# A change to a kernel

A Trainium2 kernel in raw Bass. Each change is traced through the code before it is run; then its result is given, and at the end why.

## The inputs

From the reference program:

~~~python
D_MODEL = 1024
BATCH = 1
SEQ = 4096
DEPTH = 1
DEC_BATCH = 8
DEC_SEQ = 16
PAST_LEN = 1024
CHUNK = 64
SSD_WIDTH = D_MODEL // 2
SSD_HEAD_DIM = 64
SSD_HEADS = SSD_WIDTH // SSD_HEAD_DIM
SSD_GROUPS = 2
SSD_HEADS_PER_GROUP = SSD_HEADS // SSD_GROUPS
SSD_STATE = 128
CONV_WIDTH = 4
CONV_DIM = SSD_WIDTH + 2 * SSD_GROUPS * SSD_STATE
GMLP_WIDTH = D_MODEL - SSD_WIDTH
GMLP_GROUPS = 8
GMLP_GROUP_DIM = GMLP_WIDTH // GMLP_GROUPS
GMLP_CHUNK = 128
IN_PROJ = SSD_WIDTH + CONV_DIM + SSD_HEADS + 2 * GMLP_WIDTH
N_EXPERT_GROUPS = 4
EXPERTS_PER_GROUP = 8
N_EXPERTS = N_EXPERT_GROUPS * EXPERTS_PER_GROUP
TOP_K_IN_GROUP = 2
D_EXPERT = 256
MOE_BLOCK = 128
EPS = 1e-6
kernel_name = "hybrid_ssd_gmlp_hmoe_stream_step"
~~~

The reference program's inputs, by name, type and shape:

~~~text
x_prompt: float32 [1, 4096, 1024]
x_sample: float32 [8, 16, 1024]
cache_conv: float32 [1, 8, 3, 1024]
state_ssm: float32 [1, 8, 8, 64, 128]
norm1_g: float32 [1, 1024]
w_in: float32 [1, 1024, 2568]
conv_w: float32 [1, 4, 1024]
conv_b: float32 [1, 1024]
dt_bias: float32 [1, 8]
a_log: float32 [1, 8]
d_skip: float32 [1, 8]
ssm_norm_g: float32 [1, 512]
ln_v_g: float32 [1, 512]
ln_v_b: float32 [1, 512]
w_spatial: float32 [1, 8, 128, 128]
b_spatial: float32 [1, 8, 128]
w_out: float32 [1, 1024, 1024]
norm2_g: float32 [1, 1024]
w_router_group: float32 [1, 1024, 4]
b_router_group: float32 [1, 4]
w_router_expert: float32 [1, 1024, 32]
b_router_expert: float32 [1, 32]
w_gate: float32 [1, 32, 1024, 256]
w_up: float32 [1, 32, 1024, 256]
w_down: float32 [1, 32, 256, 1024]
final_norm_g: float32 [1024]
~~~

## The kernel

This version passes the check below. Parts that the changes do not touch are left out, as marked.

~~~python
from contextlib import ExitStack
import concourse.bass as bass
from concourse import mybir
F32 = mybir.dt.float32
I32 = mybir.dt.int32
U32 = mybir.dt.uint32
ALU = mybir.AluOpType
ACT = mybir.ActivationFunctionType
AX = mybir.AxisListType
P = 128
D = 1024
KD = D // P
SEQ = 4096
NP = SEQ // P
NT = NP + 1
T = NT * P
SB, SL = 8, 16
# ... lines 18 to 25 left out
NG, EG = 4, 8
NE = NG * EG
DE = 256
NR = NG + NE
# ... lines 30 to 35 left out
NBLK = 2 * T // P + NE
EPS = 1e-6
ARTANH = (2.000000007681758, 0.6666632164140268, 0.40024595229739224, 0.27965157758356346, 0.28157778304302755)
BIG = 1e30
class Steps:
    def __init__(self, eng, sem, fence=lambda n, k: None):
        self.eng, self.sem, self.base, self.n, self.fence = eng, sem, 0, 0, fence
    def inc(self, ins):
        self.n += 1
        ins.then_inc(self.sem, 1)
    def wait(self):
        self.eng.wait_ge(self.sem, self.base + self.n)
        self.fence(self.base, 0)
    def link(self, ins):
        self.inc(ins)
        self.wait()
    def loop_begin(self, per_turn):
        self.before, self.per_turn = self.base + self.n, per_turn
    def loop_at(self, turn):
        self.base, self.n = turn * self.per_turn + self.before, 0
    def loop_end(self, turns):
        assert self.n == self.per_turn, (self.n, self.per_turn)
        self.base, self.n = self.before + turns * self.per_turn, 0
def after(eng, sem, n):
    if isinstance(n, int) and n <= 0:
        return
    eng.wait_ge(sem, n)
DVE_TURN, POOL_TURN = 102, 32
def build(nc, x_prompt, x_sample, cache_conv, state_ssm, norm1_g, w_in, conv_w, conv_b, dt_bias, a_log,
# ... lines 65 to 68 left out
    with ctx:
        def sb(name, shape, dt=F32):
            return ctx.enter_context(nc.sbuf_tensor(name, shape, dt))
        def ps(name, shape):
            return ctx.enter_context(nc.psum_tensor(name, shape, F32))
        def sem(name):
            return ctx.enter_context(nc.semaphore(name))
        x2_d = nc.dram_tensor("x2_rows", [T, D], F32).ap()
        h2_d = nc.dram_tensor("h2_rows", [T, D], F32).ap()
        ys_d = nc.dram_tensor("expert_rows", [NBLK * P, D], F32).ap()
        slot_d = nc.dram_tensor("slot_tokens", [NE * T, 1], I32).ap()
        ARENA = KD * INP
        arena = sb("arena", [P, ARENA])
        w_in_sb = arena[:, :].rearrange("p (k n) -> p k n", k=KD)
        w_out_sb = sb("w_out_sb", [P, KD, D])
        ident = sb("ident", [P, P])
# ... lines 85 to 88 left out
        ones = sb("ones", [P, P])
        row_s = sb("row_s", [P, SB])
        iota_g = sb("iota_g", [P, NG])
        iota_e = sb("iota_e", [P, NE])
        neg_half = sb("neg_half", [P, 2])
# ... lines 94 to 99 left out
        aneg_b = sb("aneg_b", [P, H])
        rb_b = sb("rb_b", [P, NR])
# ... lines 102 to 108 stand in the diff
        hT = [sb(f"hT{u}", [P, KD, P]) for u in range(2)]
        xbc = sb("xbc", [P, CD])
# ... lines 111 to 123 left out
        tmp = sb("tmp", [P, W])
        ycat = sb("ycat", [P, D])
# ... lines 126 to 132 stand in the diff
        e_in = sb("e_in", [P, 3 * H])
        e_out = sb("e_out", [P, 3 * H])
        bn6 = sb("bn6", [P, 6])
        mv = sb("mv", [P, 2])
        sq = sb("sq", [P, 4])
        rs = sb("rs", [P, 8])
        lgs = sb("lgs", [P, NR])
        rt = sb("rt", [P, 16])
        gex = sb("gex", [P, NG + 1])
        gexo = sb("gexo", [P, NG + 1])
        eqt = sb("eqt", [P, NE])
        em = sb("em", [P, NE])
        oh = sb("oh", [P, 3, NE])
        rk = sb("rk", [P, NE])
        carry = sb("carry", [P, NE])
# ... lines 148 to 159 stand in the diff
        SS = ps("SS", [P, 2, 512])
        YB = ps("YB", [P, 512])
        MB = ps("MB", [P, 512])
        dt_p, acs_p, tot_p = MB[:, 0:H], MB[:, H:2 * H], MB[:, 2 * H:3 * H]
# ... lines 164 to 170 stand in the diff
            dt_done dt_read lg_read cb_read rank_read dtneg_ready dtexp_ready dtrec_ready dt_ready trid_ready acs_done bcast_done
# ... lines 172 to 183 stand in the diff
        win_loaded = [sem(f"win_loaded{k}") for k in range(2)]
        const_loaded, ws_loaded, wout_loaded = sem("const_loaded"), sem("ws_loaded"), sem("wout_loaded")
        slots_zeroed, scattered = sem("slots_zeroed"), sem("scattered")
# ... lines 187 to 200 stand in the diff
        x2_tiles = x2_d.rearrange("(t p) d -> t p d", p=P)
        h2_tiles = h2_d.rearrange("(t p) d -> t p d", p=P)
        ys_tiles = ys_d.rearrange("(t p) d -> t p d", p=P)
        def at_tile(tiles, t):
            if isinstance(t, int):
                return tiles[t, :, :]
            return tiles[bass.ds(t, 1), :, :].rearrange("a p d -> (a p) d")
# ... lines 208 to 211 left out
        used = [0]
        def take(n):
            used[0] += n
            assert used[0] <= ARENA, used[0]
            return arena[:, used[0] - n:used[0]]
# ... lines 217 to 223 left out
        xT_s = take(CB * SB * (SL + CW - 1)).rearrange("p (b q l) -> p b q l", b=CB, q=SB)
        cache_sb = take(CD)
        adt_e = take(W)
        st_dec = take(4 * SB)
# ... lines 228 to 244 stand in the diff
            return ap.rearrange("p a b -> p (a b)")
        class Turn:
# ... lines 247 to 253 left out
        def over_tiles(eng, turn, steps=None, per_turn=0):
            turn(Turn(0, 0))
            turn(Turn(0, 1))
            last = NP // 2 - 2
# ... lines 258 to 268 left out
        def transpose8(pe, src, waits, done):
# ... lines 270 to 277 left out
        def project(pe, u, out, col, n, done, waits):
# ... lines 279 to 283 left out
        def pe_turn(pe, tn):
# ... lines 285 to 291 left out
            before = (lambda b: [("xT_out", 3 + b)]) if tn.first else \
# ... lines 293 to 443 left out
            nc.tensor.transpose(MB[:, 0:NROW], rows[0:NROW, :], ident[0:NROW, 0:NROW]).then_inc(s["cols_full"], 1)
# ... lines 445 to 591 left out
        V = nc.vector
# ... lines 593 to 596 left out
        def dve_turn(dve, st, tn):
# ... lines 598 to 610 left out
            for w in range(CW - 1, -1, -1):
                for c in range(CB):
                    if tn.sample:
                        src, dst = xT_s[:, c, :, w:w + SL], xc[:, c, :].rearrange("p (q l) -> p q l", q=SB)
                    else:
                        src, dst = xT[:, c, w:w + P], xc[:, c, :]
                    if w == CW - 1:
                        ins = V.tensor_scalar(dst, src, tap[:, w, c:c + 1], cols[:, R_CBIAS + c:R_CBIAS + c + 1], ALU.mult, ALU.add)
                    else:
                        ins = V.scalar_tensor_tensor(out=dst, in0=src, scalar=tap[:, w, c:c + 1], in1=dst, op0=ALU.mult, op1=ALU.add)
# ... lines 621 to 640 left out
            for g in range(G):
                ins = V.tensor_tensor(dec[:, half(g), :], dec[:, half(g), :],
# ... lines 643 to 687 left out
                V.tensor_tensor(x_res[u][:, c], x_res[u][:, c], PB[b][:, :], ALU.add).then_inc(s["x2_half"], 1)
# ... lines 689 to 750 left out
            V.tensor_tensor(carry[:, :], carry[:, :], cnt_p, ALU.add).then_inc(s["rank_read"], 1)
# ... lines 752 to 768 left out
        def dve_sample_masks(dve, st):
# ... lines 770 to 775 left out
            for g in range(G):
                ins = V.tensor_tensor(bmask[:, g, :, :],
# ... lines 778 to 789 left out
                V.tensor_tensor(o, o, SS[:, 1, :].rearrange("p (q n) -> p q n", q=4), ALU.add).then_inc(s["smp_new"], 1)
# ... lines 791 to 800 left out
            V.tensor_copy(cols[:, :], MB[:, 0:NROW]).then_inc(s["cols_out"], 1)
# ... lines 802 to 819 left out
        def fence(n, k):
            if not isinstance(n, int):
                nc.gpsimd.tensor_tensor(spare[:, k:k + 1], neg_half[:, 0:1], neg_half[:, 0:1], ALU.mult)
# ... lines 823 to 825 left out
        def pool_turn(pool, st, tn):
# ... lines 827 to 845 left out
            if isinstance(i, int) and i == NP - 1:
                pool.wait_ge(s["dt_done"], NT)
                nc.gpsimd.memset(ws_nat[:, :, :], 0.0).then_inc(s["smp_zero"], 1)
            pool.wait_ge(s["x2sq_ready"], i + 1)
            fence(i, 1)
            root(pool, st, rs[:, 1:2], sq[:, 1:2], 1.0 / D, 1).then_inc(s["x2r_ready"], 1)
        def pool_v(pool, st, t):
            pool.wait_ge(s["bn_ready"], t + 1)
            fence(t, 1)
            root(pool, st, rs[:, 4:5], mv[:, 1:2], 1.0, 1).then_inc(s["vr_ready"], 1)
# ... lines 856 to 875 left out
        def pool_scatter(pool, i):
# ... lines 877 to 880 left out
            for k in range(2):
                nc.gpsimd.indirect_dma_start(out=slot_d[:, :], out_offset=bass.IndirectOffsetOnAxis(ap=slots[:, k:k + 1], axis=0),
                                             in_=slots[:, 2:3], in_offset=None).then_inc(scattered, 16)
        def pool_phase1(pool):
            g = nc.gpsimd
            st = Steps(pool, pool_step, fence)
# ... lines 887 to 893 stand in the diff
            st.link(g.memset(slot_zero[:], 0))
            select(ident[:], ident[:], ALU.not_equal, 1.0, 0, [[-1, P]], 1)
            select(tri[:], ones[:], ALU.is_ge, 0.0, 0, [[1, P]], -1)
# ... lines 897 to 900 left out
            select(q_of, ones[:].rearrange("p (q l) -> p q l", q=SB), ALU.is_ge, 0.0, 0, [[-SL, SB], [0, SL]], 1)
            select(q_of, q_of, ALU.is_ge, 0.0, SL - 1, [[SL, SB], [0, SL]], -1)
# ... lines 903 to 913 stand in the diff
                if t == 1:
                    pool.wait_ge(s["x_scaled"], 1)
                root(pool, st, rs[:, 0:1], sq[:, 0:1], 1.0 / D, 1).then_inc(s["xr_ready"], 1)
# ... lines 917 to 920 left out
        def sp_turn(sp, tn):
            i, j, u = tn.i, tn.j, tn.u
            v = 1 - u
            if tn.next3:
                sp.wait_ge(s["xT_full"], 2 * (i + 2))
                sp.dma_start(x_in[v][:, :], input_tile(i + 3)).then_inc(x_loaded[v], 16)
            if tn.prev:
                sp.wait_ge(s["h2_ready"], i)
                sp.dma_start(at_tile(x2_tiles, i - 1), x_res[v][:, :]).then_inc(x2_stored, 16)
                sp.dma_start(at_tile(h2_tiles, i - 1), h2[:, :]).then_inc(h2_stored, 16)
# ... lines 931 to 936 stand in the diff
                sp.wait_ge(s["dt_done"], NT)
                sp.dma_start(cache_sb[0:SB * (CW - 1), :], cache_conv.rearrange("a q l c -> (a q l) c")).then_inc(smp_cache_loaded, 16)
# ... lines 939 to 943 left out
            if tn.sample:
                sp.wait_ge(s["xbc1_out"], NT)
                for k in range(CW - 1):
                    sp.dma_start(conv_sample[0, :, k, :], xbc[SL - CW + 1 + k::SL, :]).then_inc(convs_stored, 16)
                sp.wait_ge(s["v_ready"], NT)
                sp.dma_start(gmlp_v_sample.rearrange("a q l c -> (a q l) c"), gv[:, :]).then_inc(vs_stored, 16)
            if tn.end:
                sp.wait_ge(s["smp_new"], 8)
                sp.dma_start(ssm_sample.rearrange("a q (b h) d n -> (h d) (a q) b n", b=4), st_old).then_inc(ssm_stored, 16)
                sp.wait_ge(s["stateT_out"], 1)
                sp.dma_start(ssm_prompt.rearrange("a q (b h) d n -> (h d) (a q b) n", b=4),
                             tmp[:, :].rearrange("p (b n) -> p b n", b=4)).then_inc(ssm_stored, 16)
        def sp_phase1(sp):
            for u in range(2):
                sp.dma_start(x_in[u][:, :], input_tile(u)).then_inc(x_loaded[u], 16)
            def row(dst, src):
                sp.dma_start(dst, src).then_inc(const_loaded, 16)
                count[0] += 1
            count = [0]
# ... lines 963 to 983 left out
            sp.dma_start(x_res[0][:, :], input_tile(0)).then_inc(res_loaded[0], 16)
            sp.dma_start(w_out_sb[:, :, :], w_out[0, :, :].rearrange("(k p) n -> p k n", p=P)).then_inc(wout_loaded, 16)
            sp.wait_ge(s["xT_full"], 2)
            sp.dma_start(x_in[0][:, :], input_tile(2)).then_inc(x_loaded[0], 16)
            sp.wait_ge(s["consts"], 1)
            for k in range(8):
                sp.dma_start(slot_d.rearrange("(c p n) a -> c p (n a)", c=8, p=P)[k, :, :], slot_zero[:, :]).then_inc(slots_zeroed, 16)
            over_tiles(sp, lambda tn: sp_turn(sp, tn))
        TAB_OFF, TAB_SLOT, TAB_WAIT = 0, 1, 2
# ... lines 993 to 1035 stand in the diff
            pk = flat(pickk[:, :, :])
            st.link(V.tensor_copy(pickk[:, :, :], picks[:, :, 0:2]))
            st.link(V.tensor_tensor(pos_t, over_t(iota_e[:, :]), pk.rearrange("p (t a) -> p t a", a=1).broadcast_to(shape2), ALU.is_equal))
# ... lines 1039 to 1042 left out
        def sp_phase2(sp):
            def load(e, slot):
                w = SLOT[slot]
                gup = w[:, 0:KD * 2 * DE].rearrange("p (k n) -> p k n", k=KD)
                dn = w[:, KD * 2 * DE:].rearrange("p (k n) -> p k n", k=2)
                def of(x):
                    return x[0, e, :, :] if isinstance(e, int) else x[0, bass.ds(e, 1), :, :].rearrange("a k n -> (a k) n")
                sp.dma_start(gup[:, :, 0:DE], of(w_gate).rearrange("(k p) n -> p k n", p=P)).then_inc(w_loaded, 16)
                sp.dma_start(gup[:, :, DE:], of(w_up).rearrange("(k p) n -> p k n", p=P)).then_inc(w_loaded, 16)
                sp.dma_start(dn, of(w_down).rearrange("(k p) n -> p k n", p=P)).then_inc(w_loaded, 16)
# ... lines 1053 to 1101 stand in the diff
            after(pe, s["hb_ready"], b - 1)
            for k in range(KD):
# ... lines 1104 to 1273 stand in the diff
            pe_phase1(pe)
            pe_phase2(pe)
# ... lines 1276 to 1294 stand in the diff
            sp_phase2(sp)
            sp_phase3(sp)
# ... lines 1297 to 1312 left out
    for i, shape in enumerate(_OUTS):
# ... lines 1314 to 1317 left out
~~~

## The check

Each version is built for the chip and then run in the instruction-level simulator with its race detector on. The run must end, and the outputs must be finite and agree with the reference within bounds. A version can fail by a data race, a semaphore race, a deadlock, NaN or inf, wrong values, a read of memory that it has not written, or a refusal by the build. The simulator fills memory that was never written with NaN and refuses most reads of bytes that still belong to an earlier tile.

## Change 1, to the kernel above

~~~diff
--- before.py
+++ after.py
@@ -102,7 +102,6 @@
         wr_sb = sb("wr_sb", [P, KD, NR])
         wsT = sb("wsT", [P, H, P])
         slot_zero = sb("slot_zero", [P, NE * T // P // 8], I32)
-        iota_b = sb("iota_b", [P, NBLK])
         cols = sb("cols", [P, NROW])
         x_in = [sb(f"x_in{u}", [P, D]) for u in range(2)]
         x_res = [sb(f"x_res{u}", [P, D]) for u in range(2)]
@@ -126,7 +125,8 @@
         tT = sb("tT", [P, KD, P])
         h2 = sb("h2", [P, D])
         rows = h2[0:NROW, 0:P]
-        iota_i = ycat[:, 0:NR + 1 + NBLK].bitcast(I32)
+        iota_i = ycat[:, 0:NR + 1].bitcast(I32)
+        slots32 = ycat[:, 0:NE].bitcast(I32)
         dt_t = sb("dt_t", [P, H])
         adt = sb("adt", [P, H])
         dtw = sb("dtw", [P, 8, H])
@@ -148,12 +148,13 @@
         slots = sb("slots", [P, 3], I32)
         spare = sb("spare", [P, 4])
         picks = sb("picks", [P, NT, 6])
-        pend_i = sb("pend_i", [P, NE], I32)
-        tab = sb("tab", [P, 3, NBLK], I32)
+        pend_i = sb("pend_i", [P, P], I32)
+        tab = sb("tab", [P, 4, P], I32)
+        misc = sb("misc", [P, 2], I32)
+        tcol = sb("tcol", [P, 5])
+        tok0 = sb("tok0", [P, 1])
         rowpos = sb("rowpos", [P, NT, 2], I32)
         idx = [sb(f"idx{u}", [P, 1], I32) for u in range(2)]
-        fidx = [sb(f"fidx{u}", [P, 2], I32) for u in range(2)]
-        wts = sb("wts", [P, 2])
         hb2 = [gv[:, 0:DE], gv[:, DE:2 * DE]]
         PB = [ps(f"PB{u}", [P, 512]) for u in range(2)]
         TB = [ps(f"TB{u}", [P, 4, P]) for u in range(2)]
@@ -164,7 +165,7 @@
         cb_p = MB[:, 32:32 + G * P]
         lg_p, rk_p, cnt_p = MB[:, 288:288 + NR], MB[:, 324:324 + NE], MB[:, 356:356 + NE]
         sd_p = MB[:, 400:400 + 4 * SB]
-        names = """started consts w_scaled eout_a cols_full cols_out ws_full ws_out states_zero
+        names = """consts w_scaled eout_a cols_full cols_out ws_full ws_out
             xsq_ready xr_ready x_scaled xT_full xT_out
             proj0 proj1 proj_gv proj_gu proj_z xbc0_out xbc1_out gv_out gu_out z_out
             xbcT_full xbcT_out halo_saved conv_done zs_ready xc_ready cb_done xb_full xb_out
@@ -172,12 +173,12 @@
             ein_ready eout_ready seg_done decay_ready dec_ready xw_ready
             mixed_done bn_ready vr_ready v_ready ycat_hi
             ydiag_done yoff_done states_done state_ready gated_ready ysq_ready yr_ready ycat_ready
-            ycT_full ycT_out out0 out1 x2_half x2_ready x2sq_ready x2r_ready h2_ready
+            ycT_full ycT_out out0 out1 x2_half x2sq_ready x2r_ready h2_ready
             h2T_full h2T_out logits_done gexin_ready gexout_ready pick_ready rank_done slots_ready
             smp_zero smp_cache_T smp_cache_out smp_ws_T smp_ws_out smp_st_T smp_st_out smp_masks smp_dec_full
             smp_dec_out smp_new stateT_full stateT_out
-            fenced tables gx_T gx_out0 gx_out1 gu_full silu_out hb_ready hbT_full hbT_out dn_full dn_out0 dn_out1
-            idx_free fin_idx fin_sq fin_r fin_out""".split()
+            tab_cols tab_rows tab_half fenced tables gx_T gx_out0 gx_out1 gu_full silu_out hb_ready hbT_full hbT_out dn_full dn_out0 dn_out1
+            fin_add fin_idx fin_sq fin_r fin_out""".split()
         s = {n: sem(n) for n in names}
         x_loaded = [sem(f"x_loaded{u}") for u in range(2)]
         res_loaded = [sem(f"res_loaded{u}") for u in range(2)]
@@ -187,14 +188,14 @@
         x2_stored, h2_stored = sem("x2_stored"), sem("h2_stored")
         convp_stored, convs_stored, vs_stored, ssm_stored = (sem(n) for n in ("convp_stored", "convs_stored", "vs_stored", "ssm_stored"))
         smp_cache_loaded, smp_st_loaded, smp_ws_loaded = sem("smp_cache_loaded"), sem("smp_st_loaded"), sem("smp_ws_loaded")
-        w_loaded = sem("w_loaded")
+        w_loaded, ys_filled = sem("w_loaded"), sem("ys_filled")
         idx_loaded = [sem(f"idx_loaded{u}") for u in range(2)]
         gathered = [sem(f"gathered{u}") for u in range(2)]
         ys_stored = [sem(f"ys_stored{u}") for u in range(2)]
-        fx_loaded = [sem(f"fx_loaded{u}") for u in range(2)]
-        fy_gathered = [sem(f"fy_gathered{u}") for u in range(2)]
+        fx_loaded = [sem(f"fx_loaded{r}") for r in range(4)]
+        fy_gathered = [sem(f"fy_gathered{r}") for r in range(4)]
         fy_stored = [sem(f"fy_stored{u}") for u in range(2)]
-        gf_loaded, fin_w, fin_one, fin_add, pool_fin = (sem(n) for n in ("gf_loaded", "fin_w", "fin_one", "fin_add", "pool_fin"))
+        gf_loaded, fin_w, fin_one, pool_fin = (sem(n) for n in ("gf_loaded", "fin_w", "fin_one", "pool_fin"))
         dve_step, pool_step = sem("dve_step"), sem("pool_step")
         x_tiles = x_prompt.rearrange("a (t p) d -> (a t) p d", p=P)
         y_tiles = y_prompt.rearrange("a (t p) d -> (a t) p d", p=P)
@@ -228,17 +229,17 @@
         used[0] = 0
         WSLOT = KD * 2 * DE + 2 * D
         SLOT = [take(WSLOT) for _ in range(2)]
-        cmp_t = take(NBLK * NE).rearrange("p (b e) -> p b e", e=NE)
-        tab_i = take(2 * NE).bitcast(I32)
-        tab_f = take(2 * NBLK).rearrange("p (a b) -> p a b", a=2)
-        tab_b = take(NBLK).bitcast(I32)
         pickk = take(2 * NT).rearrange("p (t a) -> p t a", a=2)
         pos_t = take(2 * NT * NE).rearrange("p (t e) -> p t e", e=NE)
         used[0] = 0
-        y_row = [[take(D) for _ in range(2)] for _ in range(2)]
+        FB = 4
+        y_row = [[take(D) for _ in range(2)] for _ in range(FB)]
+        x_row = [take(D) for _ in range(FB)]
         fin_o = [take(D) for _ in range(2)]
         gf_b = take(D)
         fin_s = take(D)
+        fidx = [take(2).bitcast(I32) for _ in range(FB)]
+        wts = [take(2) for _ in range(FB)]
         def half(b):
             return slice(4 * b, 4 * b + 4)
         def flat(ap):
@@ -887,7 +888,7 @@
             def select(out, in_, op, fill, base, pattern, mult):
                 st.link(g.affine_select(out=out, in_=in_, compare_op=op, fill=fill, base=base, pattern=pattern,
                                         channel_multiplier=mult))
-            g.memset(neg_half[:], -0.5).then_inc(s["started"], 1)
+            st.inc(g.memset(neg_half[:], -0.5))
             st.inc(g.memset(ident[:], 0.0))
             st.inc(g.memset(ones[:], 1.0))
             st.inc(g.memset(row_s[:], 1.0))
@@ -903,11 +904,10 @@
             st.link(g.tensor_tensor(tri_s[:], tri[:], blk_s[:], ALU.mult))
             st.inc(g.iota(iota_i[:, 0:NG], pattern=[[1, NG]], base=-NG, channel_multiplier=0))
             st.inc(g.iota(iota_i[:, NG:NR], pattern=[[1, NE]], base=-NE, channel_multiplier=0))
-            st.inc(g.iota(iota_i[:, NR:NR + 1], pattern=[[1, 1]], base=0, channel_multiplier=1))
-            st.link(g.iota(iota_i[:, NR + 1:], pattern=[[1, NBLK]], base=0, channel_multiplier=0))
+            st.link(g.iota(iota_i[:, NR:NR + 1], pattern=[[1, 1]], base=0, channel_multiplier=1))
             st.inc(g.tensor_copy(iota_g[:], iota_i[:, 0:NG]))
             st.inc(g.tensor_copy(iota_e[:], iota_i[:, NG:NR]))
-            st.inc(g.tensor_copy(iota_b[:], iota_i[:, NR + 1:]))
+            st.inc(g.tensor_copy(tok0[:], iota_i[:, NR:NR + 1]))
             g.tensor_copy(tok_id[:], iota_i[:, NR:NR + 1]).then_inc(s["consts"], 1)
             for t in range(2):
                 pool.wait_ge(s["xsq_ready"], t + 1)
@@ -931,6 +931,8 @@
             if tn.next:
                 after(sp, x2_stored, 16 * i)
                 sp.dma_start(x_res[v][:, :], input_tile(i + 1)).then_inc(res_loaded[v], 16)
+            if tn.next:
+                sp.dma_start(at_tile(ys_tiles, 2 * T // P + i), at_tile(x_tiles, i)).then_inc(ys_filled, 16)
             if isinstance(i, int) and i == NP - 1:
                 sp.wait_ge(s["xbc1_out"], NP)
                 sp.dma_start(conv_prompt[0, 0, :, :], xbc[P - CW + 1:, :]).then_inc(convp_stored, 16)
@@ -993,43 +995,70 @@
         hTb = xdt[:, 0:2 * P].rearrange("p (k t) -> p k t", k=2)
         silu_g = [ycat[:, 0:DE], ycat[:, DE:2 * DE]]
         YBv = YB[:, 0:2 * P].rearrange("p (k t) -> p k t", k=2)
-        def over_blocks(eng, turn):
-            turn(0, 0, False)
-            turn(0, 1, False)
-            last = NBLK // 2 - 1
-            with eng.Fori(1, last) as j:
-                turn(j, 0, False)
-                turn(j, 1, False)
-            turn(last, 0, False)
-            turn(last, 1, True)
+        SURE = 2 * T // P // 2
+        def entry(eng, row, at, low, high):
+            return eng.value_load(tab[0:1, row, bass.ds(at, 1)], min_val=low, max_val=high)
+        def pairs_used(eng):
+            return eng.value_load(misc[0:1, 0:1], min_val=SURE, max_val=NBLK // 2)
+        def over_pairs(eng, pair):
+            used = pairs_used(eng)
+            pair(0)
+            with eng.Fori(1, SURE) as j:
+                pair(j)
+            with eng.Fori(SURE, NBLK // 2) as j:
+                with eng.If(j < used):
+                    pair(j)
+            return used
         def dve_tables(dve, st):
-            cnt, nb, pend, pstart = eqt[:, :], em[:, :], oh[:, 0, :], oh[:, 1, :]
-            st.link(V.tensor_scalar(tab_i[:, 0:NE], carry[:, :], float(P - 1), None, ALU.add))
-            st.link(V.tensor_scalar(tab_i[:, NE:2 * NE], tab_i[:, 0:NE], 7, None, ALU.logical_shift_right))
-            st.link(V.tensor_copy(nb, tab_i[:, NE:2 * NE]))
+            nb, some, pend, pstart, nth = (eqt[:, :], em[:, :], oh[:, 0, :], oh[:, 1, :], oh[:, 2, :])
+            ni = slots32[:, 0:NE]
+            col = [rt[:, c:c + 1] for c in range(12)]
+            block, ebase, kth, start, place, last = col[0:6]
+            st.link(V.tensor_scalar(ni, carry[:, :], float(P - 1), None, ALU.add))
+            st.link(V.tensor_scalar(ni, ni, 7, None, ALU.logical_shift_right))
+            st.link(V.tensor_copy(nb, ni))
+            st.inc(V.tensor_scalar(some, nb, 1.0, None, ALU.min))
             st.link(V.tensor_tensor_scan(out=pend, data0=ones[:, 0:NE], data1=nb, initial=0.0, op0=ALU.mult, op1=ALU.add))
+            st.link(V.memset(some[:, 0:1], 1.0))
             st.inc(V.tensor_tensor(pstart, pend, nb, ALU.subtract))
-            st.link(V.tensor_scalar(pend_i[:, :], pend, 1.0, None, ALU.add))
-            shape = [P, NBLK, NE]
-            def over_b(x):
-                return x.rearrange("p (a e) -> p a e", a=1).broadcast_to(shape)
-            def over_e(x):
-                return x.rearrange("p (b a) -> p b a", a=1).broadcast_to(shape)
-            st.link(V.tensor_tensor(cmp_t, over_b(pend), over_e(iota_b[:, :]), ALU.is_le))
-            st.link(V.tensor_reduce(tab_f[:, 0, :], cmp_t, AX.X, ALU.add))
-            st.link(V.tensor_scalar(tab_f[:, 0, :], tab_f[:, 0, :], float(NE - 1), float(-NE), ALU.min, ALU.add))
-            st.link(V.tensor_tensor(cmp_t, over_b(iota_e[:, :]), over_e(tab_f[:, 0, :]), ALU.is_equal))
-            st.link(V.tensor_tensor(cmp_t, cmp_t, over_b(pstart), ALU.mult))
-            st.link(V.tensor_reduce(tab_f[:, 1, :], cmp_t, AX.X, ALU.add))
-            st.link(V.tensor_tensor(tab_f[:, 1, :], iota_b[:, :], tab_f[:, 1, :], ALU.subtract))
-            st.link(V.tensor_scalar(tab_f[:, 1, :], tab_f[:, 1, :], float(T // P - 1), float(P), ALU.min, ALU.mult))
-            st.link(V.scalar_tensor_tensor(out=tab_f[:, 1, :], in0=tab_f[:, 0, :], scalar=float(T), in1=tab_f[:, 1, :],
-                                           op0=ALU.mult, op1=ALU.add))
-            st.inc(V.tensor_scalar(tab[:, TAB_OFF, :], tab_f[:, 1, :], float(NE * T), None, ALU.add))
-            st.inc(V.tensor_scalar(tab[:, TAB_WAIT, :], tab_f[:, 0, :], float(NE + 1), 48.0, ALU.add, ALU.mult))
-            st.link(V.tensor_scalar(tab_b[:, :], tab_f[:, 0, :], float(NE), None, ALU.add))
-            st.link(V.tensor_scalar(tab_b[:, :], tab_b[:, :], 1, None, ALU.bitwise_and))
-            V.tensor_scalar(tab[:, TAB_SLOT, :], tab_b[:, :], float(WSLOT), None, ALU.mult).then_inc(s["tables"], 1)
+            st.link(V.tensor_tensor_scan(out=nth, data0=ones[:, 0:NE], data1=some, initial=0.0, op0=ALU.mult, op1=ALU.add))
+            cmp = rk[:, :]
+            st.link(V.tensor_scalar(cmp, pend, tok0[:, :], None, ALU.is_le))
+            st.inc(V.tensor_reduce(ebase, cmp, AX.X, ALU.add))
+            st.link(V.tensor_tensor(cmp, cmp, some, ALU.mult))
+            st.inc(V.tensor_reduce(kth, cmp, AX.X, ALU.add))
+            st.link(V.tensor_scalar(last, nth[:, NE - 1:NE], -1.0, None, ALU.add))
+            st.inc(V.tensor_tensor(kth, kth, last, ALU.min))
+            st.link(V.tensor_scalar(ebase, ebase, float(NE - 1), float(-NE), ALU.min, ALU.add))
+            st.link(V.tensor_scalar(cmp, iota_e[:, :], ebase, None, ALU.is_equal))
+            st.link(V.tensor_tensor(cmp, cmp, pstart, ALU.mult))
+            st.link(V.tensor_reduce(start, cmp, AX.X, ALU.add))
+            st.link(V.tensor_tensor(place, tok0[:, :], start, ALU.subtract))
+            st.link(V.tensor_scalar(place, place, float(T // P - 1), float(P), ALU.min, ALU.mult))
+            st.inc(V.scalar_tensor_tensor(out=place, in0=ebase, scalar=float(T), in1=place, op0=ALU.mult, op1=ALU.add))
+            st.link(V.tensor_copy(ni[:, 0:1], kth))
+            st.link(V.tensor_scalar(ni[:, 0:1], ni[:, 0:1], 1, None, ALU.bitwise_and))
+            st.inc(V.tensor_scalar(tcol[:, 0:1], place, float(NE * T), None, ALU.add))
+            st.inc(V.tensor_scalar(tcol[:, 1:2], ni[:, 0:1], float(WSLOT), None, ALU.mult))
+            st.inc(V.tensor_scalar(tcol[:, 2:3], kth, 1.0, 48.0, ALU.add, ALU.mult))
+            st.link(V.tensor_scalar(cmp, nth, tok0[:, :], None, ALU.is_le))
+            st.link(V.tensor_reduce(start, cmp, AX.X, ALU.add))
+            st.link(V.tensor_scalar(tcol[:, 3:4], start, float(NE - 1), None, ALU.min))
+            st.inc(V.tensor_scalar(last, tok0[:, :], 1.0, None, ALU.add))
+            st.wait()
+            st.link(V.tensor_scalar(cmp, nth, last, None, ALU.is_le))
+            st.link(V.tensor_tensor(cmp, cmp, pend, ALU.mult))
+            st.link(V.tensor_reduce(start, cmp, AX.X, ALU.max))
+            V.tensor_scalar(tcol[:, 4:5], start, 1.0, None, ALU.add).then_inc(s["tab_cols"], 1)
+            st.inc(V.tensor_copy(misc[:, 1:2], nth[:, NE - 1:NE]))
+            st.link(V.tensor_scalar(misc[:, 0:1], pend[:, NE - 1:NE], 1.0, None, ALU.add))
+            st.link(V.tensor_scalar(misc[:, 0:1], misc[:, 0:1], 1, None, ALU.logical_shift_right))
+            dve.wait_ge(s["tab_rows"], 1)
+            V.tensor_copy(tab[0:1, :, :], MB[0:1, :].rearrange("p (a b) -> p a b", a=4)).then_inc(s["tab_half"], 1)
+            dve.wait_ge(s["tab_rows"], 2)
+            V.tensor_copy(pend_i[0:1, :], MB[0:1, 0:P]).then_inc(s["tables"], 1)
+        def dve_rows_of_picks(dve, st):
+            pstart = oh[:, 1, :]
             shape2 = [P, 2 * NT, NE]
             def over_t(x):
                 return x.rearrange("p (a e) -> p a e", a=1).broadcast_to(shape2)
@@ -1053,49 +1082,49 @@
             sp.wait_ge(ssm_stored, 32)
             sp.wait_ge(s["smp_new"], 8)
             load(0, 0)
+            sp.wait_ge(s["tables"], 1)
             sp.wait_ge(w_loaded, 48)
-            load(1, 1)
-            sp.wait_ge(s["tables"], 1)
+            experts = sp.value_load(misc[0:1, 1:2], min_val=1, max_val=NE)
+            with sp.If(1 < experts):
+                load(entry(sp, 3, 1, 0, NE - 1), 1)
             with sp.Fori(1, NE // 2) as m:
                 for c in range(2):
-                    e = 2 * m + c
-                    before = sp.value_load(pend_i[0:1, bass.ds(e - 2, 1)], min_val=1, max_val=NBLK + 1)
-                    sp.wait_ge(w_loaded, 48 * e)
-                    sp.wait_ge(s["dn_full"], before)
-                    load(e, c)
+                    k = 2 * m + c
+                    with sp.If(k < experts):
+                        expert = entry(sp, 3, k, 0, NE - 1)
+                        before = sp.value_load(pend_i[0:1, bass.ds(k - 2, 1)], min_val=1, max_val=NBLK + 1)
+                        sp.wait_ge(w_loaded, 48 * k)
+                        sp.wait_ge(s["dn_full"], before)
+                        load(expert, c)
         def pool_phase2(pool):
+            pool.wait_ge(s["tables"], 1)
             pool.wait_ge(scattered, 32 * NT)
             pool.wait_ge(h2_stored, 16 * NT)
-            pool.wait_ge(s["tables"], 1)
-            def numbers(b, u, j):
-                off = pool.value_load(tab[0:1, TAB_OFF, bass.ds(b, 1)], min_val=0, max_val=(NE - 1) * T + T - P)
-                pool.dma_start(idx[u][:, :], slot_d[bass.ds(off, P), :]).then_inc(idx_loaded[u], 16)
-            def turn(j, u, last):
-                b = 2 * j + u
-                if not last:
-                    numbers(b + 1, 1 - u, j)
-                pool.wait_ge(idx_loaded[u], 16 * (j + 1))
-                after(pool, s["gx_T"], 2 * (b - 1))
-                after(pool, s["fenced"], b)
-                nc.gpsimd.tensor_tensor(spare[:, 1:2], neg_half[:, 0:1], neg_half[:, 0:1], ALU.mult).then_inc(s["fenced"], 1)
-                nc.gpsimd.indirect_dma_start(out=x_in[u][:, :], out_offset=None, in_=h2_d[:, :],
-                                             in_offset=bass.IndirectOffsetOnAxis(ap=idx[u][:, 0:1], axis=0)).then_inc(gathered[u], 16)
-                pool.wait_ge(gathered[u], 16 * (j + 1))
-            numbers(0, 0, 0)
-            over_blocks(pool, turn)
-        def pe_rows(pe, u, j):
-            b = 2 * j + u
+            def gather(p):
+                offs = [entry(pool, TAB_OFF, 2 * p + u, 0, NE * T - P) for u in range(2)]
+                for u in range(2):
+                    after(pool, gathered[u], 16 * p)
+                    pool.dma_start(idx[u][:, :], slot_d[bass.ds(offs[u], P), :]).then_inc(idx_loaded[u], 16)
+                for u in range(2):
+                    b = 2 * p + u
+                    pool.wait_ge(idx_loaded[u], 16 * (p + 1))
+                    after(pool, s["gx_T"], 2 * (b - 1))
+                    after(pool, s["fenced"], b)
+                    nc.gpsimd.tensor_tensor(spare[:, 1:2], neg_half[:, 0:1], neg_half[:, 0:1], ALU.mult).then_inc(s["fenced"], 1)
+                    nc.gpsimd.indirect_dma_start(out=x_in[u][:, :], out_offset=None, in_=h2_d[:, :],
+                                                 in_offset=bass.IndirectOffsetOnAxis(ap=idx[u][:, 0:1], axis=0)).then_inc(gathered[u], 16)
+            gather(0)
+            return over_pairs(pool, lambda j: gather(j + 1))
+        def pe_rows(pe, b, u, j):
             pe.wait_ge(gathered[u], 16 * (j + 1))
             for k in range(2):
                 after(pe, s[f"gx_out{k}"], b)
                 for c in range(4):
-                    x = x_in[u][:, (4 * k + c) * P:(4 * k + c + 1) * P]
-                    mm = nc.tensor.transpose(TB[k][:, c, :], x, ident[:])
+                    mm = nc.tensor.transpose(TB[k][:, c, :], x_in[u][:, (4 * k + c) * P:(4 * k + c + 1) * P], ident[:])
                 mm.then_inc(s["gx_T"], 1)
-        def pe_gate_up(pe, u, j):
-            b = 2 * j + u
-            slot = pe.value_load(tab[0:1, TAB_SLOT, bass.ds(b, 1)], min_val=0, max_val=WSLOT)
-            ready = pe.value_load(tab[0:1, TAB_WAIT, bass.ds(b, 1)], min_val=48, max_val=48 * NE)
+        def pe_gate_up(pe, b, u):
+            slot = entry(pe, TAB_SLOT, b, 0, WSLOT)
+            ready = entry(pe, TAB_WAIT, b, 48, 48 * NE)
             pe.wait_ge(w_loaded, ready)
             for k in range(2):
                 pe.wait_ge(s[f"gx_out{k}"], b + 1)
@@ -1104,170 +1133,206 @@
                 mm = nc.tensor.matmul(PB[u][:, :], hT[u][:, k, :], arena[:, bass.ds(slot + k * 2 * DE, 2 * DE)],
                                       start=k == 0, stop=k == KD - 1)
             mm.then_inc(s["gu_full"], 1)
+        def pe_table_rows(pe):
+            pe.wait_ge(s["tab_cols"], 1)
+            pe.wait_ge(s["rank_read"], NT)
+            for c in range(4):
+                mm = nc.tensor.transpose(MB[0:1, c * P:(c + 1) * P], tcol[:, c:c + 1], ident[:])
+            mm.then_inc(s["tab_rows"], 1)
+            pe.wait_ge(s["tab_half"], 1)
+            nc.tensor.transpose(MB[0:1, 0:P], tcol[:, 4:5], ident[:]).then_inc(s["tab_rows"], 1)
         def pe_phase2(pe):
+            pe_table_rows(pe)
+            pe.wait_ge(s["stateT_out"], 1)
             pe.wait_ge(s["tables"], 1)
-            pe.wait_ge(s["stateT_out"], 1)
             pe.wait_ge(s["h2T_out"], 2 * NT)
             pe.wait_ge(s["h2_ready"], NT)
-            pe.wait_ge(s["smp_new"], 8)
-            def turn(j, u, last):
-                b = 2 * j + u
-                nj, nu = (j, 1) if u == 0 else (j + 1, 0)
-                if not last:
-                    pe_rows(pe, nu, nj)
-                    pe_gate_up(pe, nu, nj)
-                pe.wait_ge(s["hb_ready"], b + 1)
-                after(pe, s["hbT_out"], b)
-                for k in range(2):
-                    mm = nc.tensor.transpose(YBv[:, k, :], hb2[u][:, k * P:(k + 1) * P], ident[:])
-                mm.then_inc(s["hbT_full"], 1)
-                slot = pe.value_load(tab[0:1, TAB_SLOT, bass.ds(b, 1)], min_val=0, max_val=WSLOT)
-                pe.wait_ge(s["hbT_out"], b + 1)
-                for n in range(2):
-                    after(pe, s[f"dn_out{n}"], b)
+            def pair(j):
+                for u in range(2):
+                    b = 2 * j + u
+                    nj, nu = (j, 1) if u == 0 else (j + 1, 0)
+                    pe_gate_up(pe, 2 * nj + nu, nu)
+                    pe.wait_ge(s["hb_ready"], b + 1)
+                    after(pe, s["hbT_out"], b)
                     for k in range(2):
-                        mm = nc.tensor.matmul(SS[:, n, :], hTb[:, k, :],
-                                              arena[:, bass.ds(slot + KD * 2 * DE + k * D + n * 512, 512)],
-                                              start=k == 0, stop=k == 1)
-                mm.then_inc(s["dn_full"], 1)
-            pe_rows(pe, 0, 0)
+                        mm = nc.tensor.transpose(YBv[:, k, :], hb2[u][:, k * P:(k + 1) * P], ident[:])
+                    mm.then_inc(s["hbT_full"], 1)
+                    pe_rows(pe, b + 2, u, j + 1)
+                    slot = entry(pe, TAB_SLOT, b, 0, WSLOT)
+                    pe.wait_ge(s["hbT_out"], b + 1)
+                    for n in range(2):
+                        after(pe, s[f"dn_out{n}"], b)
+                        for k in range(2):
+                            mm = nc.tensor.matmul(SS[:, n, :], hTb[:, k, :],
+                                                  arena[:, bass.ds(slot + KD * 2 * DE + k * D + n * 512, 512)],
+                                                  start=k == 0, stop=k == 1)
+                    mm.then_inc(s["dn_full"], 1)
+            pe_rows(pe, 0, 0, 0)
+            pe_rows(pe, 1, 1, 0)
             pe_gate_up(pe, 0, 0)
-            over_blocks(pe, turn)
+            over_pairs(pe, pair)
         def act_phase2(act):
             act.wait_ge(x2_stored, 16 * NT)
+            act.wait_ge(ys_filled, 16 * NP)
+            act.wait_ge(s["tables"], 1)
             def rows0(b, u):
                 act.wait_ge(s["gx_T"], 2 * b + 1)
                 after(act, s["gu_full"], b - 1)
                 nc.scalar.activation(hT[u][:, half(0), :], TB[0][:, :, :], ACT.Copy).then_inc(s["gx_out0"], 1)
-            def turn(j, u, last):
-                b = 2 * j + u
-                if not last:
-                    rows0(b + 1, 1 - u)
+            def silu(b, u):
                 act.wait_ge(s["gu_full"], b + 1)
                 after(act, s["hb_ready"], b - 1)
                 nc.scalar.activation(silu_g[u], PB[u][:, 0:DE], ACT.Silu).then_inc(s["silu_out"], 1)
-                act.wait_ge(s["hbT_full"], b + 1)
-                after(act, s["dn_full"], b + 1)
-                nc.scalar.activation(hTb, YBv, ACT.Copy).then_inc(s["hbT_out"], 1)
-                act.wait_ge(s["dn_full"], b + 2)
-                after(act, ys_stored[u], 16 * j)
-                nc.scalar.activation(x_res[u][:, 0:512], SS[:, 0, :], ACT.Copy).then_inc(s["dn_out0"], 1)
-                act.wait_ge(s["dn_out1"], b + 1)
-                act.wait_ge(s["dn_out0"], b + 1)
-                act.dma_start(at_tile(ys_tiles, b), x_res[u][:, :]).then_inc(ys_stored[u], 16)
+            def pair(j):
+                for u in range(2):
+                    b = 2 * j + u
+                    act.wait_ge(s["hbT_full"], b + 1)
+                    after(act, s["dn_full"], b + 1)
+                    nc.scalar.activation(hTb, YBv, ACT.Copy).then_inc(s["hbT_out"], 1)
+                    silu(b + 1, 1 - u)
+                    rows0(b + 2, u)
+                    act.wait_ge(s["dn_full"], b + 2)
+                    after(act, ys_stored[u], 16 * j)
+                    nc.scalar.activation(x_res[u][:, 0:512], SS[:, 0, :], ACT.Copy).then_inc(s["dn_out0"], 1)
+                    act.wait_ge(s["dn_out1"], b + 1)
+                    act.wait_ge(s["dn_out0"], b + 1)
+                    act.dma_start(at_tile(ys_tiles, b), x_res[u][:, :]).then_inc(ys_stored[u], 16)
             rows0(0, 0)
-            over_blocks(act, turn)
+            rows0(1, 1)
+            silu(0, 0)
+            return over_pairs(act, pair)
         def dve_phase2(dve):
             def rows1(b, u):
                 dve.wait_ge(s["gx_T"], 2 * b + 2)
                 after(dve, s["gu_full"], b - 1)
                 V.tensor_copy(hT[u][:, half(1), :], TB[1][:, :, :]).then_inc(s["gx_out1"], 1)
-            def turn(j, u, last):
-                b = 2 * j + u
-                if not last:
-                    rows1(b + 1, 1 - u)
+            def gate(b, u):
                 dve.wait_ge(s["silu_out"], b + 1)
                 after(dve, s["hbT_full"], b - 1)
                 V.tensor_tensor(hb2[u], silu_g[u], PB[u][:, DE:], ALU.mult).then_inc(s["hb_ready"], 1)
-                dve.wait_ge(s["dn_full"], b + 2)
-                after(dve, ys_stored[u], 16 * j)
-                V.tensor_copy(x_res[u][:, 512:], SS[:, 1, :]).then_inc(s["dn_out1"], 1)
+            def pair(j):
+                for u in range(2):
+                    b = 2 * j + u
+                    gate(b + 1, 1 - u)
+                    rows1(b + 2, u)
+                    dve.wait_ge(s["dn_full"], b + 2)
+                    after(dve, ys_stored[u], 16 * j)
+                    V.tensor_copy(x_res[u][:, 512:], SS[:, 1, :]).then_inc(s["dn_out1"], 1)
             dve.wait_ge(x2_stored, 16 * NT)
+            dve.wait_ge(s["tables"], 1)
             rows1(0, 0)
-            over_blocks(dve, turn)
+            rows1(1, 1)
+            gate(0, 0)
+            return over_pairs(dve, pair)
+        LAST = NP // FB
         def over_out(eng, turn):
-            turn(0, 0)
-            turn(0, 1)
-            with eng.Fori(1, NP // 2) as j:
-                turn(j, 0)
-                turn(j, 1)
-            turn(NP // 2, 0)
+            for r in range(FB):
+                turn(0, r)
+            with eng.Fori(1, LAST - 1) as q:
+                for r in range(FB):
+                    turn(q, r)
+            for t in range(NP - FB, NT):
+                turn(t // FB, t % FB)
+        def ahead(q, r, n):
+            q, r = q + (r + n) // FB, (r + n) % FB
+            if isinstance(q, int) and FB * q + r > NP:
+                return None
+            return q, r
+        def whole(eng, used):
+            eng.wait_ge(s["gx_T"], 4 * used + 4)
+            eng.wait_ge(s["dn_full"], 2 * used + 1)
         def sp_phase3(sp):
-            sp.wait_ge(s["dn_full"], NBLK + 1)
+            whole(sp, pairs_used(sp))
             sp.dma_start(gf_b, final_norm_g.rearrange("(a n) -> a n", a=1).broadcast_to([P, D])).then_inc(gf_loaded, 16)
-            for u in range(2):
-                sp.wait_ge(s["gx_T"], 2 * NBLK)
-                sp.dma_start(x_in[u][:, :], x2_tiles[u, :, :]).then_inc(fx_loaded[u], 16)
-            def turn(j, u):
-                t = 2 * j + u
+            def load(q, r):
+                sp.dma_start(x_row[r], at_tile(x2_tiles, FB * q + r)).then_inc(fx_loaded[r], 16)
+            for r in range(FB):
+                load(0, r)
+            def turn(q, r):
+                t = FB * q + r
                 sp.wait_ge(s["fin_out"], t + 1)
                 known = isinstance(t, int)
                 out = y_sample.rearrange("b l d -> (b l) d") if known and t == NP else at_tile(y_tiles, t)
-                sp.dma_start(out, fin_o[u]).then_inc(fy_stored[u], 16)
-                if not known or t + 2 <= NP:
-                    sp.dma_start(x_in[u][:, :], at_tile(x2_tiles, t + 2)).then_inc(fx_loaded[u], 16)
-            turn(0, 0)
-            turn(0, 1)
-            with sp.Fori(1, NP // 2 - 1) as j:
-                turn(j, 0)
-                turn(j, 1)
-            for t in range(NP - 2, NT):
-                turn(t // 2, t % 2)
+                sp.dma_start(out, fin_o[r % 2]).then_inc(fy_stored[r % 2], 16)
+                if not isinstance(q, int) or ahead(q, r, FB):
+                    load(q + 1, r)
+            over_out(sp, turn)
             for u in range(2):
                 sp.wait_ge(fy_stored[u], 16 * (NP // 2 + 1 - u))
             for sm, n in ((convp_stored, 1), (convs_stored, CW - 1), (vs_stored, 1), (ssm_stored, 2), (x2_stored, NT), (h2_stored, NT)):
                 sp.wait_ge(sm, 16 * n)
-        def pool_phase3(pool, st):
+        def pool_phase3(pool, used):
+            whole(pool, used)
             for u in range(2):
-                pool.wait_ge(ys_stored[u], 16 * (NBLK // 2))
-            def turn(j, u):
-                t = 2 * j + u
+                pool.wait_ge(gathered[u], 16 * used + 16)
+                pool.wait_ge(ys_stored[u], 16 * used)
+            fence(used, 3)
+            def gather(q, r):
+                t = FB * q + r
                 pool.wait_ge(s["fin_idx"], t + 1)
-                after(pool, s["fin_out"], t - 1)
+                after(pool, s["fin_add"], t - FB + 1)
                 fence(t, 2)
                 for k in range(2):
-                    nc.gpsimd.indirect_dma_start(out=y_row[u][k], out_offset=None, in_=ys_d[:, :],
-                                                 in_offset=bass.IndirectOffsetOnAxis(ap=fidx[u][:, k:k + 1], axis=0)).then_inc(fy_gathered[u], 16)
-                if isinstance(t, int) and t == 0:
-                    return
-                pool_r(t - 1)
-            def pool_r(t):
+                    nc.gpsimd.indirect_dma_start(out=y_row[r][k], out_offset=None, in_=ys_d[:, :],
+                                                 in_offset=bass.IndirectOffsetOnAxis(ap=fidx[r][:, k:k + 1], axis=0)).then_inc(fy_gathered[r], 16)
+            def turn(q, r):
+                t = FB * q + r
+                nxt = ahead(q, r, FB - 1)
+                if nxt:
+                    gather(*nxt)
+                o = r % 2
                 pool.wait_ge(s["fin_sq"], t + 1)
                 fence(t, 1)
-                nc.gpsimd.tensor_scalar(rs[:, 0:1], sq[:, 0:1], 1.0 / D, EPS, ALU.mult, ALU.add).then_inc(pool_fin, 1)
+                nc.gpsimd.tensor_scalar(rs[:, o:o + 1], sq[:, o:o + 1], 1.0 / D, EPS, ALU.mult, ALU.add).then_inc(pool_fin, 1)
                 pool.wait_ge(pool_fin, t + 1)
-                nc.gpsimd.tensor_tensor(rs[:, 0:1], rs[:, 0:1], neg_half[:, 0:1], ALU.pow).then_inc(s["fin_r"], 1)
+                nc.gpsimd.tensor_tensor(rs[:, o:o + 1], rs[:, o:o + 1], neg_half[:, 0:1], ALU.pow).then_inc(s["fin_r"], 1)
+            for r in range(FB - 1):
+                gather(0, r)
             over_out(pool, turn)
-            pool_r(NP)
-        def act_phase3(act):
-            def turn(j, u):
-                t = 2 * j + u
-                act.wait_ge(fin_add, t + 1)
-                nc.scalar.activation(fin_s, x_in[u][:, :], ACT.Square, accum_out=sq[:, 0:1]).then_inc(s["fin_sq"], 1)
+        def act_phase3(act, used):
+            def turn(q, r):
+                t = FB * q + r
+                act.wait_ge(s["fin_add"], t + 1)
+                after(act, s["fin_r"], t - 1)
+                nc.scalar.activation(fin_s, x_row[r], ACT.Square, accum_out=sq[:, r % 2:r % 2 + 1]).then_inc(s["fin_sq"], 1)
                 act.wait_ge(s["fin_sq"], t + 1)
             over_out(act, turn)
-        def dve_phase3(dve):
-            def turn(j, u):
-                t = 2 * j + u
+        def dve_phase3(dve, used):
+            def prepare(q, r):
+                t = FB * q + r
                 known = isinstance(t, int)
-                dve.wait_ge(fx_loaded[u], 16 * (j + 1))
-                dve.wait_ge(fy_gathered[u], 32 * (j + 1))
-                if not known or t + 2 <= NP:
-                    src = rowpos[:, t + 2, :] if known else rowpos[:, bass.ds(t + 2, 1), :].rearrange("p a c -> p (a c)")
-                    V.tensor_copy(fidx[u][:, :], src).then_inc(s["fin_idx"], 1)
+                src = rowpos[:, t, :] if known else rowpos[:, bass.ds(t, 1), :].rearrange("p a c -> p (a c)")
+                V.tensor_copy(fidx[r], src).then_inc(s["fin_idx"], 1)
                 w = picks[:, t, 4:6] if known else picks[:, bass.ds(t, 1), 4:6].rearrange("p a c -> p (a c)")
-                after(dve, s["fin_out"], t)
-                V.tensor_copy(wts[:, :], w).then_inc(fin_w, 1)
+                V.tensor_copy(wts[r], w).then_inc(fin_w, 1)
+            def turn(q, r):
+                t = FB * q + r
                 dve.wait_ge(fin_w, t + 1)
-                V.scalar_tensor_tensor(out=x_in[u][:, :], in0=y_row[u][0], scalar=wts[:, 0:1], in1=x_in[u][:, :],
+                dve.wait_ge(fx_loaded[r], 16 * (q + 1))
+                dve.wait_ge(fy_gathered[r], 32 * (q + 1))
+                V.scalar_tensor_tensor(out=x_row[r], in0=y_row[r][0], scalar=wts[r][:, 0:1], in1=x_row[r],
                                        op0=ALU.mult, op1=ALU.add).then_inc(fin_one, 1)
+                if not (isinstance(t, int) and t == 0):
+                    scale(*ahead(q - 1, r, FB - 1))
                 dve.wait_ge(fin_one, t + 1)
-                V.scalar_tensor_tensor(out=x_in[u][:, :], in0=y_row[u][1], scalar=wts[:, 1:2], in1=x_in[u][:, :],
-                                       op0=ALU.mult, op1=ALU.add).then_inc(fin_add, 1)
+                V.scalar_tensor_tensor(out=x_row[r], in0=y_row[r][1], scalar=wts[r][:, 1:2], in1=x_row[r],
+                                       op0=ALU.mult, op1=ALU.add).then_inc(s["fin_add"], 1)
+                dve.wait_ge(s["fin_add"], t + 1)
+                if not isinstance(q, int) or ahead(q, r, FB):
+                    prepare(q + 1, r)
+            def scale(q, r):
+                t = FB * q + r
+                o = r % 2
                 dve.wait_ge(s["fin_r"], t + 1)
-                after(dve, fy_stored[u], 16 * j)
-                V.scalar_tensor_tensor(out=fin_o[u], in0=x_in[u][:, :], scalar=rs[:, 0:1], in1=gf_b,
+                count = 2 * q + r // 2
+                after(dve, fy_stored[o], 16 * count)
+                V.scalar_tensor_tensor(out=fin_o[o], in0=x_row[r], scalar=rs[:, o:o + 1], in1=gf_b,
                                        op0=ALU.mult, op1=ALU.mult).then_inc(s["fin_out"], 1)
             dve.wait_ge(gf_loaded, 16)
-            for u in range(2):
-                V.tensor_copy(fidx[u][:, :], rowpos[:, u, :]).then_inc(s["fin_idx"], 1)
-            turn(0, 0)
-            turn(0, 1)
-            with dve.Fori(1, NP // 2 - 1) as j:
-                turn(j, 0)
-                turn(j, 1)
-            for t in range(NP - 2, NT):
-                turn(t // 2, t % 2)
+            for r in range(FB):
+                prepare(0, r)
+            over_out(dve, turn)
+            scale(LAST, 0)
         block = ctx.enter_context(nc.Block())
         @block.tensor
         def _(pe):
@@ -1276,19 +1341,17 @@
         @block.scalar
         def _(act):
             act_phase1(act)
-            act_phase2(act)
-            act_phase3(act)
+            act_phase3(act, act_phase2(act))
         @block.vector
         def _(dve):
             st = dve_phase1(dve)
             dve_tables(dve, st)
-            dve_phase2(dve)
-            dve_phase3(dve)
+            dve_rows_of_picks(dve, st)
+            dve_phase3(dve, dve_phase2(dve))
         @block.gpsimd
         def _(pool):
             st = pool_phase1(pool)
-            pool_phase2(pool)
-            pool_phase3(pool, st)
+            pool_phase3(pool, pool_phase2(pool))
         @block.sync
         def _(sp):
             sp_phase1(sp)
~~~

### Trace

1. Hunks in order.
- `iota_b` goes; `iota_i` shrinks to 37 columns; `slots32` is a view of `ycat`.
- `pend_i`, `tab` widen to 128; `misc`, `tcol`, `tok0` are new; SBUF `fidx`, `wts` go.
- Semaphores: `started`, `states_zero`, `x2_ready`, `idx_free` go; `tab_cols`, `tab_rows`, `tab_half`, `ys_filled` come; `fx_loaded`, `fy_gathered` become four each; `fin_add` moves into `s`.
- Arena: the table scratch goes; phase 3 gets four `y_row` pairs, four `x_row`, `fidx`, `wts`.
- Pool setup: `neg_half` counted by `st.inc`; `tok0` copied.
- SP phase 1 fills `ys_tiles` 66 + i.
- Tables are built in columns and transposed through MB.
- Phase 2 runs over pairs with a run-time bound and prefetches two blocks of rows.
- Phase 3 becomes a four-deep ring.

2. Sizes. T = 4224, NBLK = 66 + 32 = 98. `SURE` = 33. 8448 assignments give at least 66 blocks and at most 97, so `(blocks + 1) >> 1` lies in 33..49, within `max_val=NBLK // 2`. Prefetch reaches table index 2·49 + 1 = 99, inside 128. SBUF growth is under 1 KiB, so no sum is taken. Arena phase 3: 8192 + 4096 + 2048 + 1024 + 1024 + 16 = 16400, below 8·2568 = 20544.

3. Fill. `tn.next` also guards `input_tile(i + 1)`, so i runs 0..31 and writes blocks 66..97: 32 DMAs. ACT waits `ys_filled` 16·32 before its first store to `ys`, so the overlapping stores are ordered, and Pool's later gathers follow through `ys_stored`.

4. Are the tables right when an expert is empty? `some[:,0]` is forced to 1, matching the unconditional `load(0, 0)`. With expert 0 empty, pend[0] = 0 and `kth` for block 0 counts 1, so block 0 takes load 1. Column 3 counts `nth <= k`, which is the first expert whose `nth` is k + 1. Column 4 takes max pend where `nth <= k + 1`, the end of load k, plus 1. Lowest value 1, as `min_val=1` requires. Blocks past the end clip to expert 31, `kth` clips to the last load, and the offset clips to 31·T + 32·128 = NE·T − P. `slot_d` is zero-filled, so padding gathers token 0.

5. DVE hazards in `dve_tables`. Read-after-write pairs are closed by `link`, whose wait covers all earlier `inc`s; `some` is linked by the scan before the memset rewrites it. One pair stands without a wait: `st.inc(V.tensor_reduce(ebase, cmp, ...))` then a write of `cmp`. Is that a race? It is write-after-read on one queue. The Trainium skill's VectorE page says the next op does not start until the pipe empties; its stale cases are read-after-write only. The page also says an unheld op may start earlier, so the reading rests on streaming order, which the page does not state for a write-after-read. This stays open as a small remainder.

6. Transposes. `tcol[:, c:c+1]` is [128,1], out MB[0:1,128], four fill one 2 KiB bank. DVE reads only after `tab_rows`; PE overwrites only after `tab_half`; the last copy increments `tables`. `misc` and `tab` therefore precede `tables`. Before that PE waits `tab_cols` and `rank_read` NT. Could another MB reader remain? DVE's last rank read is covered. Where the state transpose lands is left out, though four 128-column blocks do not fit among MB's printed slices without covering them.

7. The removed `pe.wait_ge(s["smp_new"], 8)`. It guarded SS. SP still waits `smp_new` 8 before `load(0, 0)`, and `pe_gate_up(0)` waits `w_loaded` at least 48, so the first SS write follows it.

8. Pair loop, pair 0. PE issues rows 0, rows 1, gate_up 0. Rows 1 needs `gx_out` 1, given by `rows0(0)` and `rows1(0)`. ACT then does rows0(1), silu(0); DVE rows1(1), gate(0) gives `hb_ready` 1. PE: gate_up 1 (gx_out 2), hbT 0, rows 2 (gx_out 2), dn 0 (hbT_out 1). ACT: hTb copy, silu 1 (gu_full 2), rows0(2) (gx_T 5), dn copy (dn_full 2, given the extra earlier increment that the old `NBLK + 1` also counts). DVE: gate 1, rows1(2) (gx_T 6), dn copy. No cycle. A middle b holds: `hT[u]` waits gu_full b + 1 for rows b + 2, PB[1-u] is free after hb_ready b. At the end gx_T = 4·used + 4 and dn_full = 2·used + 1, exactly `whole`.

9. Pool gathers 0..used. `idx[u]` is rewritten after `gathered[u]` 16p; `x_in[u]` after gx_T 2(b−1), that is rows b−2. Final count 16·used + 16 matches phase 3.

10. Weights. Load k waits for the end of load k−2. Gate_up for the first block of load k precedes dn of its predecessor, which belongs to load k−1, so dn of load k−2 is already issued. No deadlock. Skipped loads are never waited for, since `kth` is clipped to experts − 1.

11. Phase 3 coverage: t = 0..3, q = 1..6, then 28..32. Pool gathers 0..2 ahead, then t + 3, ending at 32 from t = 29. `fin_idx` for t + 3 comes from DVE turn t−1. `fin_add` t−3 frees the y_row of t−4. Pool turn t−1 needs `fin_add` t, given before DVE turn t waits `fin_r` t inside `scale`. No cycle.

12. Ring reuse. `x_row[r]` reloads after `fin_out` t + 1, which follows the square through fin_sq and fin_r. `fin_o` count 2q + r//2 equals t//2. Final stores are 17 and 16, as waited. `sq` column waits `fin_r` t−1. Does Pool overwrite `rs` column o while scale(t−2) reads it? Pool waits fin_sq t + 1, hence fin_add t + 1, issued two turns later on DVE's strict FIFO. That closes by DVE's one-after-another execution.

13. Arena overlap. SP, Pool wait `whole` before overwriting weights; dn_full also covers the last prefetched gate_up, because matmuls complete in program order. `pos_t` (12288..14466) lies inside the range the old `cmp_t` wrote (12288..15424), and is finished by DVE before `rows1` lets dn_full advance.

14. Removed names: no printed line still uses them; left-out lines cannot be checked. Forecast: a pass. The riskiest access is PE's early write of MB, closed by `pe.wait_ge(s["rank_read"], NT)` with `tab_cols`; the unwaited `cmp` rewrite of step 5 and the `rs` reuse are the residual chances of a reported race.

Verdict before the run: it passes the check (chance of passing: 75 in 100).

### Result

The version passed the check.

## Why change 1 passed

A near version deadlocked:

~~~text
DeadlockException: Deadlock detected!
simulate(): machine quiescent with 5 timeline(s) still parked — deadlock:
  The program has branches, so an instruction said to be still to come may never run.
  Core 0: PL is stuck at I-7138 (RegisterAlu, just before kernel.py:823): fin_idx (Sem208) is 33 and must be >= 34. Everything found on this core that adds to it has run; DVE I-6090 (TensorCopy, kernel.py:1305) is the last in program order.
  Core 0: SP is stuck at I-7580 (DMACopy, kernel.py:1251): fin_out (Sem211) is 30 and must be >= 31. DVE I-6118 (TensorScalarPtr, kernel.py:1329) would add 1, but comes 1 instruction after I-6117, where DVE is stuck; 2 more instructions would add to it.
[cut]
~~~

From that version to this one (the hunks that bear on the fault; 11 others are left out):

~~~diff
--- before.py
+++ after.py
@@ -1224,8 +1229,9 @@
             for r in range(FB):
                 turn(0, r)
-            with eng.Fori(1, LAST) as q:
+            with eng.Fori(1, LAST - 1) as q:
                 for r in range(FB):
                     turn(q, r)
-            turn(LAST, 0)
+            for t in range(NP - FB, NT):
+                turn(t // FB, t % FB)
         def ahead(q, r, n):
             q, r = q + (r + n) // FB, (r + n) % FB
~~~

The easiest place to break was the peeled tail of phase 3. Pool's `turn` gathers three tiles ahead, and `ahead` stops at the last tile only through `isinstance(q, int) and FB * q + r > NP`. Inside the `Fori` of `over_out` the index is symbolic, so the guard cannot fire.

`with eng.Fori(1, LAST - 1) as q:` with LAST = 8 runs q = 1..6. The last looped turn is t = 27, which gathers 30. `for t in range(NP - FB, NT):` then runs 28..32 with plain integers. Turn 29 gathers 32, and turns 30 to 32 gather nothing.

The near version ran `eng.Fori(1, LAST)` in `over_out`, so q reached 7. At q = 7, r = 2 (t = 30), Pool set out to gather tile 33 and waited first for `fin_idx` 34. The message says that `fin_idx` is 33 and that everything that adds to it has run, so DVE had prepared only the 33 tiles 0..32; DVE's loop in that version is not printed. Pool stops before its t = 30 root, so `fin_r` cannot reach 31. DVE's `scale` of tile 30 likely waits there, and SP sees `fin_out` at 30, needing 31.

The rule comes from the code, confirmed by the message: a Python-time bound must be met by unrolled turns.

On a chip. No chip run of this version is shown, and a pass in the simulator leaves that open.

The trace in hindsight. The forecast was right. Step 11 decided it: q = 1..6, then 28..32, gathers ending at 32 from t = 29.

Step 12 is false in "issued two turns later": `scale` of t−2 is issued in DVE turn t−1 and the add that makes `fin_add` t + 1 in turn t, one turn later.

Step 13 is false in "`pos_t` (12288..14466)": `pickk` takes 12288..12354 and `pos_t` 12354..14466.

Step 6 rested partly on left-out lines for the state transpose, and step 14 for removed names. The run reported nothing for these, nor for the unwaited `cmp` rewrite of step 5 or the `rs` reuse; that settles them for the checker only. The closing choice of MB as riskiest missed the tail that the near version broke.

To carry over. When a software-pipelined loop looks ahead and its end guard tests for a Python integer, check that every turn whose look-ahead passes the last item is unrolled outside the run-time loop, and count the producer's total increments against the largest wait.
